# A change to a kernel

A Trainium2 kernel in raw Bass. Each change is traced through the code before it is run; then its result is given, and at the end why.

## The inputs

From the reference program:

~~~python
D_MODEL = 1024
BATCH = 1
SEQ = 256
DEPTH = 1
DEC_BATCH = 1
DEC_SEQ = 512
PAST_LEN = 128
MIX_WIDTH = D_MODEL
HG_HEADS = 4
HG_KEY_DIM = 128
HG_VAL_DIM = (MIX_WIDTH // 2) // HG_HEADS
HG_FWIDTH = HG_HEADS * HG_KEY_DIM
HG_WIDTH = HG_HEADS * HG_VAL_DIM
HG_CHUNK = 64
DA_HEADS = 4
DA_QK_DIM = 64
DA_VAL_DIM = 2 * DA_QK_DIM
DA_QK_WIDTH = DA_HEADS * 2 * DA_QK_DIM
DA_WIDTH = DA_HEADS * DA_VAL_DIM
ROT_DIM = DA_QK_DIM // 4
ROPE_THETA = 500000.0
Q_BLOCK = 128
N_EXPERTS = 16
CAPACITY_FACTOR = 2
D_FF = 2816
NORM_EPS = 1e-6
IN_WIDTHS = (HG_FWIDTH, HG_FWIDTH, HG_FWIDTH, HG_WIDTH, HG_WIDTH, DA_QK_WIDTH, DA_QK_WIDTH, DA_WIDTH)
IN_WIDTH = HG_FWIDTH * 3 + HG_WIDTH * 2 + DA_QK_WIDTH * 2 + DA_WIDTH
kernel_name = "hymba_hgrn2_diffattn_ec_moe_encoder"
_drawn_inputs = setup_inputs
def setup_inputs(seed: int = 0) -> dict:
    key = jax.random.key(seed)
    ks = jax.random.split(key, 20)
    def nrm(k, shape, scale):
        return jax.random.normal(k, shape, jnp.float32) * scale
    def gain(k, shape):
        return 1.0 + 0.02 * jax.random.normal(k, shape, jnp.float32)
    return {
        "x_prompt": nrm(ks[0], (BATCH, SEQ, D_MODEL), 1.0),
        "x_sample": nrm(ks[1], (DEC_BATCH, DEC_SEQ, D_MODEL), 1.0),
        "norm1_w": gain(ks[2], (DEPTH, D_MODEL)),
        "w_in": nrm(ks[3], (DEPTH, D_MODEL, IN_WIDTH), D_MODEL ** -0.5),
        "hg_lb_fwd": nrm(ks[4], (DEPTH + 1, HG_FWIDTH), 0.1),
        "hg_lb_bwd": nrm(ks[5], (DEPTH + 1, HG_FWIDTH), 0.1),
        "hg_norm_w": gain(ks[6], (DEPTH, HG_VAL_DIM)),
        "q_norm_w": gain(ks[7], (DEPTH, DA_QK_DIM)),
        "k_norm_w": gain(ks[8], (DEPTH, DA_QK_DIM)),
        "lambda_q1": nrm(ks[9], (DEPTH, DA_QK_DIM), 0.1),
        "lambda_k1": nrm(ks[10], (DEPTH, DA_QK_DIM), 0.1),
        "lambda_q2": nrm(ks[11], (DEPTH, DA_QK_DIM), 0.1),
        "lambda_k2": nrm(ks[12], (DEPTH, DA_QK_DIM), 0.1),
        "subln_w": gain(ks[13], (DEPTH, DA_VAL_DIM)),
        "w_out": nrm(ks[14], (DEPTH, MIX_WIDTH, D_MODEL), MIX_WIDTH ** -0.5),
        "norm2_w": gain(ks[15], (DEPTH, D_MODEL)),
        "router_w": nrm(ks[16], (DEPTH, D_MODEL, N_EXPERTS), D_MODEL ** -0.5),
        "w1": nrm(ks[17], (DEPTH, N_EXPERTS, D_MODEL, D_FF), D_MODEL ** -0.5),
        "w3": nrm(ks[18], (DEPTH, N_EXPERTS, D_MODEL, D_FF), D_MODEL ** -0.5),
        "w2": nrm(ks[19], (DEPTH, N_EXPERTS, D_FF, D_MODEL), D_FF ** -0.5),
    }
def setup_inputs(seed=0):
    import zlib
    import numpy as np
    out = dict(_drawn_inputs(seed))
    spreads = {}
    factors = {'hg_lb_fwd': 8.0,
     'hg_lb_bwd': 8.0,
     'hg_norm_w': 4.407,
     'q_norm_w': 3.783,
     'k_norm_w': 4.399,
     'lambda_q1': 5.688,
     'lambda_k1': 8.0,
     'subln_w': 3.867,
     'norm2_w': 4.108,
     'lambda_q2': 7.163,
     'lambda_k2': 8.0}
    for name, (base, spread) in spreads.items():
        noise = np.random.default_rng([zlib.crc32(name.encode()), seed]).standard_normal(out[name].shape)
        drawn = base * np.exp(spread * noise) if base else spread * noise
        out[name] = __import__('jax').numpy.asarray(drawn.astype(out[name].dtype))
    for name, factor in factors.items():
        out[name] = (out[name] * factor).astype(out[name].dtype)
    return out
~~~

## The kernel

This version passes the check below. Parts that the changes do not touch are left out, as marked.

~~~python
from contextlib import ExitStack
import numpy as np
import concourse.bass as bass
from concourse import mybir
F32 = mybir.dt.float32
F32R = mybir.dt.float32r
U32 = mybir.dt.uint32
U8 = mybir.dt.uint8
ALU = mybir.AluOpType
ACT = mybir.ActivationFunctionType
AX = mybir.AxisListType
P = 128
D = 1024
KT = D // P
PROMPT, SAMPLE = 256, 512
T = PROMPT + SAMPLE
TILES = T // P
PROMPT_TILES = PROMPT // P
HEADS = 4
HW = HEADS * P
EPS = 1e-6
QK_DIM = 64
LAM_INIT = 0.2
HC = 256
PIECES = 8 * HW // HC
FM_PIECES = 3 * HW // HC
ORDER = [2, 3, 4, 5, 0, 1]
SAMPLE_TILES = 4
FIRST_TILE = [2, 2, 2, 2, 0, 0]
KEY_TILES = [4, 4, 4, 4, 2, 2]
FM_UNITS = 3 * HEADS
TM_UNITS = (PIECES - FM_PIECES) * TILES
COLUMNS = [0, 1, 2, 3, 4, 5, 10, 11, 12, 13, 6, 7, 8, 9, 14, 15]
QK_UNITS = 4 * TILES
QK_HALVES = QK_UNITS // 3
QK_BUFS = 3
# ... lines 37 to 43 left out
KEY_BUFS = 3
# ... lines 45 to 50 left out
ATT_UNITS = TILES * HEADS
GLA_AT = 1
OUT_AT = 11
# ... lines 54 to 65 stand in the diff
GROUPS = [(0, SAMPLE_TILES), (SAMPLE_TILES, TILES)]
FF = 2816
# ... lines 68 to 73 left out
SLOTS = CAP_P + CAP_S
BLOCK_W = [1024, 1024, 768]
BLOCK_AT = [0, 1024, 2048]
# ... lines 77 to 92 left out
def build(nc, x, norm1, w_in, lbf, lbb, hgw, qw, kw, lams, subw, w_out, norm2, rw, w1, w3, w2,
          ident_d, masks_d, cos_d, sin_d, out, tm_d, qk_d, xt_d):
    perm = ExitStack()
    def sb(stack, name, shape, dt=F32, side="left"):
        return stack.enter_context(nc.sbuf_tensor(name, shape, dt, side=side))
    def sem(name):
        return perm.enter_context(nc.semaphore(name))
    ident = sb(perm, "ident", [P, P])
    norm_w = sb(perm, "head_norm_w", [P, 2])
# ... lines 102 to 119 left out
    head_ss = sb(perm, "head_ss", [P, TILES, 8])
    head_rstd = sb(perm, "head_rstd", [P, TILES, 8])
    stat2 = sb(perm, "stat2", [P, TILES])
    rstd2 = sb(perm, "rstd2", [P, TILES])
    neg_max = sb(perm, "neg_max", [P, ATT_UNITS, 2])
# ... lines 125 to 140 left out
    mixed = sb(mixed_stack, "mixed", [P, TILES, D])
# ... lines 142 to 149 left out
    before = ExitStack()
# ... lines 151 to 168 left out
    probs = [sb(att, f"probs{i}", [P, 2, 512], side="right") for i in range(PROBS)]
    probs_t = [sb(att, f"probs_t{i}", [P, 512], side="right") for i in range(2)]
    kdec_tm = [sb(att, f"kdec_tm{i}", [P, HW], side="right") for i in range(KDEC_BUFS)]
    wo_raw = [sb(att, f"wo_raw{i}", [P, D], side="right") for i in range(2)]
# ... lines 173 to 175 left out
    qt, kt_ = [[[qk_t_of[g, m, h] for h in range(HEADS)] for g in range(2)] for m in range(2)]
    att.close()
    outp = ExitStack()
    woh, wol = [None] * KT, [None] * KT
# ... lines 180 to 185 left out
    hg = [sb(outp, f"hg{i}", [P, HW]) for i in range(2)]
    w_out_parts(range(WO_EARLY, KT))
    x_again = [sb(outp, f"x_again{i}", [P, D]) for i in range(2)]
    mth = [sb(outp, f"mix_high{i}", [P, KT, P], F32R) for i in range(2)]
    mtl = [sb(outp, f"mix_low{i}", [P, KT, P], F32R) for i in range(2)]
# ... lines 191 to 220 left out
    pair = [perm.enter_context(nc.psum_tensor(f"pair{i}", [P, 1024], F32)) for i in range(4)]
    PA, PB, PC, PD = pair
# ... lines 223 to 278 left out
    ex_done = sem("score_exp")
    pd_v = sem("probs_v")
    pd_rdy = sem("probs_ready")
    pt_mm = sem("probs_transposed")
# ... lines 283 to 291 left out
    o_std = sem("out_std")
    o_v = sem("out_v")
    o_eps = sem("out_eps_squares")
# ... lines 295 to 303 stand in the diff
    mtl_done = sem("mix_low_done")
    wo_mm = sem("wo_mm")
    h_done = sem("h_done")
# ... lines 307 to 344 left out
    def tile(t):
        return slice(t * P, (t + 1) * P)
# ... lines 347 to 354 left out
        return bass.AP(at.tensor, at.offset + t0, [list(at.ap[0]), [2 * m, n // (2 * m)], [T + m, 2], [1, m]])
    def split_slot_free(hc):
# ... lines 357 to 363 stand in the diff
    def mix_bank():
        return PC[:, :].rearrange("p (k n) -> p k n", k=KT)
    def h_bank(half):
        return PD[:, half * 512:(half + 1) * 512].rearrange("p (k n) -> p k n", k=4)
    def chunk_view(buf, c):
        k, n = (UP[c][3], BLOCK_W[UP[c][0]]) if c < len(UP) else (W2_KT[c - len(UP)], D)
        return buf[:, 0:k * n].rearrange("p (k n) -> p k n", k=k)
    def chunk_size(c):
        return UP[c][3] * BLOCK_W[UP[c][0]] if c < len(UP) else W2_KT[c - len(UP)] * D
    def load_piece(sp, hc):
        c0 = COLUMNS[hc] * HC
        sp.dma_start(raw_w[:, :, :], w_in[:, c0:c0 + HC].rearrange("(k p) n -> p k n", p=P)).then_inc(w_in_sem[hc % 2], 16)
    def load_heads(sp, g):
        c0 = (PROMPT, 0)[g]
        for h in range(HEADS):
            for dst, row in ((kt_[g][h], HEADS + h), (qt[g][h], h)):
                sp.dma_start(dst[:, :], qk_d[row * P:(row + 1) * P, c0:c0 + WIDTHS[g]]).then_inc(qkt_in[g], 16)
# ... lines 381 to 383 left out
    def load_chunk(sp, e, c, ahead=0):
# ... lines 385 to 395 left out
    def _(sp):
        with nc.allow_non_contiguous_dma(reason="small constants in a transposed layout"):
            for i, t in enumerate(ORDER):
# ... lines 399 to 421 left out
            for n in range(TM_UNITS + 9):
# ... lines 423 to 430 left out
                if QK_UNITS <= n < TM_UNITS:
                    m = n - QK_UNITS
                    c0 = (COLUMNS[FM_PIECES + n // TILES] - FM_PIECES) * HC
                    sp.wait_ge(stage_full, m + 1)
                    sp.dma_start(tm_d[tile(n % TILES), c0:c0 + HC], stage[m % STAGES][:, :]).then_inc(stage_out[m % STAGES], 16)
                if n >= 8 and (n - 8) % 3 == 0 and (n - 8) // 3 < QK_HALVES:
                    q = (n - 8) // 3
                    piece, half = divmod(q, 2)
                    rows = qk_d[bass.ds((piece // 2 * HEADS + piece % 2 * 2) * P, 2 * P), half * 3 * P:(half + 1) * 3 * P]
                    sp.wait_ge(qk_ev, q + 1)
                    sp.dma_start(rows.rearrange("(j p) n -> p j n", p=P),
# ... lines 442 to 447 left out
            load_values(sp, 0)
            load_heads(sp, 1)
# ... lines 450 to 456 stand in the diff
            sp.wait_ge(kd_t, len(STATE_UNITS))
            for i in range(2):
                sp.dma_start(hg[i][:, :], tm_d[tile(ORDER[i]), HW:2 * HW]).then_inc(hg_in[i], 16)
            for k in range(2, WO_EARLY + 1):
                load_w_out(k)
            sp.wait_ge(go_mm, TILES)
            for i in range(2):
                sp.dma_start(x_again[i][:, :], x[tile(ORDER[i]), :]).then_inc(xa_in[i], 16)
            for k in range(WO_EARLY + 1, KT):
                load_w_out(k)
            sp.wait_ge(sc_mm, ATT_UNITS)
            sp.dma_start(norm2_bc[:, :], norm2.partition_broadcast(P)).then_inc(norm2_in, 16)
            sp.dma_start(rw_sb[:, :, :], rw.rearrange("(k p) e -> p k e", p=P)).then_inc(norm2_in, 16)
# ... lines 470 to 476 stand in the diff
                if t + 3 < TILES:
                    load_hg(t + 3)
                if t >= 1:
                    load_chunk(sp, 0, t - 1)
                sp.wait_ge(h_done, t + 1)
                sp.dma_start(out[tile(ORDER[t]), :], mixed[:, t, :]).then_inc(h_out[t], 16)
                if t + 2 < TILES:
                    sp.dma_start(x_again[t % 2][:, :], x[tile(ORDER[t + 2]), :]).then_inc(xa_in[t % 2], 16)
                if t >= 1:
                    sp.wait_ge(xt_done, t)
                    sp.dma_start(xt_d[tile(ORDER[t - 1]), :], mixed[:, t - 1, :]).then_inc(xt_out, 16)
            sp.wait_ge(xt_done, TILES)
            sp.dma_start(xt_d[tile(ORDER[TILES - 1]), :], mixed[:, TILES - 1, :]).then_inc(xt_out, 16)
# ... lines 490 to 503 left out
    def _(pe):
        def split_mm(dst, a_high, a_low, b_high, b_low, first, last):
            pe.matmul(dst, a_high, b_high, start=first, stop=False)
            pe.matmul(dst, a_high, b_low, start=False, stop=False)
            return pe.matmul(dst, a_low, b_high, start=False, stop=last)
        pe.wait_ge(ident_in, 16)
        def transpose_x(i):
# ... lines 511 to 513 left out
            for k in range(KT):
                mm = pe.transpose(pair[2 + i % 2][:, tile(k)], x_scaled[:, ORDER[i], tile(k)], ident[:, :])
            mm.then_inc(x_t, 1)
        def feature_major(u, part):
            hc = u // 2
            d0, d1, x0, x1, tiles = ((0, SAMPLE, PROMPT, T, SAMPLE_TILES), (512, 512 + PROMPT, 0, PROMPT, TILES))[part]
            cols = slice((u % 2) * P, (u % 2 + 1) * P)
# ... lines 521 to 530 left out
            for k in range(KT):
                mm = split_mm(pair[u % 2][:, d0:d1], wh[hc % 2][:, k, cols], wl[hc % 2][:, k, cols],
# ... lines 533 to 535 left out
        def keep_clock(bank, n):
            for _ in range(n):
                pe.matmul(bank[:, 0:P], ident[:, :], ident[:, :], start=True, stop=True)
# ... lines 539 to 562 left out
        def pairs_of_level(i):
# ... lines 564 to 575 left out
            for t in range(TILES):
                at = dst[:, t // 3 * 512 + t % 3 * P:t // 3 * 512 + t % 3 * P + P]
                query = q_fm[:, h, tile(t)] if step <= 1 else across(gate, h, m, t)
                mm = pe.matmul(at, key_mix[i % KEY_BUFS][:, tile(t)], query, start=True, stop=True)
            mm.then_inc(lu_mm, 1)
        def transpose_qk(q):
# ... lines 582 to 584 left out
            for j in range(2):
                for i in range(3):
                    mm = pe.transpose(PD[:, tile(3 * j + i)], qk_raw[q % QK_BUFS][:, i, tile(j)], ident[:, :])
# ... lines 588 to 595 left out
        def transpose_kdec(w):
# ... lines 597 to 602 left out
            for h in range(HEADS):
                mm = pe.transpose(KDEC[:, tile(h)], keys[:, h, d, tile(t)], ident[:, :])
            mm.then_inc(kd_t, 1)
        def updates(w):
# ... lines 607 to 612 left out
            for h in range(HEADS):
                mm = pe.matmul(GLA[:, tile(h)], kdec_tm[w % KDEC_BUFS][:, tile(h)], v_tm[:, t, tile(h)], start=True, stop=True)
            mm.then_inc(u_mm, 1)
        def hgrn_out(i):
            t = ORDER[i]
# ... lines 618 to 622 left out
            for h in range(HEADS):
# ... lines 624 to 628 left out
                for j, (a, b) in enumerate(terms):
                    mm = pe.matmul(GLA[:, tile(h)], a, b, start=j == 0, stop=j == len(terms) - 1)
            mm.then_inc(go_mm, 1)
        def scores(a):
            i, h = divmod(a, HEADS)
            n = KEY_TILES[i] * P
            g = 0 if i < SAMPLE_TILES else 1
# ... lines 636 to 647 stand in the diff
            pe.wait_ge(pd_rdy, a + 1)
            if a == 0:
# ... lines 650 to 652 left out
            for k in range(KEY_TILES[a // HEADS]):
                mm = pe.transpose(PT[:, tile(k)], probs[a % PROBS][:, 0, tile(k)], ident[:, :])
            mm.then_inc(pt_mm, 1)
        def values(a):
# ... lines 657 to 660 left out
            if a == SAMPLE_TILES * HEADS:
# ... lines 662 to 664 left out
            for k in range(KEY_TILES[i]):
                mm = pe.matmul(PV[:, tile(h)], probs_t[a % 2][:, tile(k)],
# ... lines 667 to 673 stand in the diff
                pe.wait_ge(mtl_done, t)
            if t >= 2:
                pe.wait_ge(lg_ev, t - 1)
            for k in range(KT):
                mm = pe.transpose(PC[:, tile(k)], mixed[:, t, tile(k)], ident[:, :])
            mm.then_inc(mt_mm, 1)
        def transpose_h(t):
            pe.wait_ge(h_done, t + 1)
            if t == 0:
                pe.wait_ge(pt_ev, ATT_UNITS)
# ... lines 684 to 687 left out
            if t == SAMPLE_TILES:
                pe.wait_ge(top_v[0], 1)
            for k in range(KT):
                mm = pe.transpose(PD[:, tile(k)], mixed[:, t, tile(k)], ident[:, :])
            mm.then_inc(ht_mm, 1)
        def logits(t):
            pe.wait_ge(ht_a, t + 1)
            pe.wait_ge(ht_v, t + 1)
            pe.wait_ge(mtl_done, min(t + 2, TILES))
# ... lines 697 to 700 left out
            for k in range(KT):
                mm = pe.matmul(LOGITS, xtt[t % 2][:, k, :], rw_sb[:, k, :], start=k == 0, stop=k == KT - 1)
            mm.then_inc(lg_mm, 1)
        def transpose_affinity(g):
            t0, t1 = GROUPS[g]
            pe.wait_ge(rt_ready, g + 1)
            for t in range(t0, t1):
                mm = pe.transpose(PD[0:EXPERTS, tile(t - t0)], aff[:, t, :], ident[:, :])
# ... lines 709 to 722 stand in the diff
                logits(t - 1)
            if t + 1 < TILES and k == 5:
                transpose_mix(t + 1)
            if t == SAMPLE_TILES and k == 6:
                transpose_affinity(0)
            for half in range(2):
                cols = slice(half * 512, (half + 1) * 512)
                mm = split_mm(pair[t % 2][:, cols], mth[t % 2][:, k, :], mtl[t % 2][:, k, :],
                              woh[k][:, cols], wol[k][:, cols], k == 0, k == KT - 1)
            if k == KT - 1:
                mm.then_inc(wo_mm, 1)
# ... lines 734 to 741 stand in the diff
                transpose_probs(a - 2)
            if 0 <= a - GLA_AT - 1 < len(STATE_UNITS):
                updates(a - GLA_AT - 1)
            if 0 <= a - OUT_AT < TILES:
# ... lines 746 to 758 stand in the diff
        pe.wait_ge(h_sq, TILES - 1)
        keep_clock(PA, 8)
        transpose_h(TILES - 1)
        keep_clock(PA, 2)
# ... lines 763 to 765 left out
        pe.transpose(PB[0:CAP_S, 0:16], slot_token[0][:, :], ident[0:EXPERTS, 0:EXPERTS])
        pe.transpose(PB[0:SLOTS, 16:32], slot_token[1][:, :], ident[0:EXPERTS, 0:EXPERTS])
        pe.transpose(PB[0:SLOTS, 32:48], slot_gate[:, :], ident[0:EXPERTS, 0:EXPERTS])
        pe.transpose(PB[0:CAP_S, 48:64], top[0][:, :], ident[0:EXPERTS, 0:EXPERTS]).then_inc(slots_t, 1)
        TB = (PC[:, 0:512], PC[:, 512:1024])
        def transpose_rows(j, value):
            if j == 0:
                pe.wait_ge(xe_in, value)
            for k in range(4):
                mm = pe.transpose(TB[j][:, k * SLOTS:(k + 1) * SLOTS], xe[:, tile(4 * j + k)],
                                  ident[0:SLOTS, 0:SLOTS])
            mm.then_inc(t_mm, 1)
        pe.wait_ge(route_done, 2)
        keep_clock(PA, 12)
# ... lines 780 to 782 left out
        def expert(e, last):
            for c in range(CHUNKS):
                pe.wait_ge(cl_done, e * CHUNKS + (c + 1))
                hi, lo = chunk_view(ch[c % SPLIT], c), chunk_view(cl[c % SPLIT], c)
                if c < len(UP):
# ... lines 788 to 795 left out
                    for k in range(n):
                        for c0 in range(0, BLOCK_W[b], 512):
                            cols = slice(c0, min(c0 + 512, BLOCK_W[b]))
                            mm = split_mm((PA, PB)[m][:, cols], xeh[:, k0 + k, :], xel[:, k0 + k, :],
                                          hi[:, k, cols], lo[:, k, cols], k0 + k == 0, k0 + k == KT - 1)
                else:
# ... lines 802 to 813 left out
                    for k, half in order:
                        kk = W2_AT[j] + k
                        cols = slice(half * 512, (half + 1) * 512)
                        mm = split_mm(PD[:, cols], hid_h[:, kk, :], hid_l[:, kk, :],
# ... lines 818 to 837 left out
    def _(act):
# ... lines 839 to 910 left out
        def qk_root(q):
            piece, half = divmod(q, 2)
            own = (slice(None), slice(3 * half, 3 * half + 3), slice(4 * piece, 4 * piece + 4))
# ... lines 914 to 919 left out
        def mix_keys(i):
# ... lines 921 to 927 left out
            act.activation(key_mix[i % KEY_BUFS][:, :].rearrange("p (b s m) -> p b s m", s=2, m=m),
                           across(keys, h, m), ACT.Copy).then_inc(key_mixed, 1)
# ... lines 930 to 939 left out
        def evac_kdec(w):
# ... lines 941 to 943 left out
            act.activation(kdec_tm[w % KDEC_BUFS][:, :], KDEC, ACT.Copy).then_inc(kd_ev, 1)
        def evac_gla(i):
            act.wait_ge(go_mm, i + 1)
            act.activation(mixed[:, i, 0:512], GLA, ACT.Copy).then_inc(go_ev, 1)
        def evac_attention(i):
            act.wait_ge(pv_mm, HEADS * (i + 1))
            act.activation(mixed[:, i, 512:1024], PV, ACT.Copy).then_inc(ao_ev, 1)
        def attention_squares(i):
            act.wait_ge(o_red, i)
            act.wait_ge(ao_ev, i + 1)
            act.activation(sq_o[:, 512:1024], mixed[:, i, 512:1024], ACT.Square).then_inc(o_sq, 1)
        def exponentials(a):
            n = KEY_TILES[a // HEADS] * P
            act.wait_ge(mx_done, a + 1)
# ... lines 958 to 964 stand in the diff
            n = KEY_TILES[a // HEADS] * P
            act.wait_ge(pt_mm, a + 1)
            if a >= 2:
                act.wait_ge(pv_mm, a - 1)
            act.activation(probs_t[a % 2][:, 0:n], PT[:, 0:n], ACT.Copy).then_inc(pt_ev, 1)
        def w_out_high(k):
            act.wait_ge(wo_in[k % 2], 16 * (k // 2 + 1))
            act.wait_ge(kd_t, len(STATE_UNITS))
            act.activation(woh[k][:, :], wo_raw[k % 2][:, :], ACT.Copy).then_inc(woh_done, 1)
        def mix_high(t):
            act.wait_ge(mt_mm, t + 1)
            if t >= 2:
                act.wait_ge(wo_mm, t - 1)
            for i in range(2):
# ... lines 979 to 984 stand in the diff
                evac_attention(done)
                if done >= SAMPLE_TILES - 1:
                    attention_squares(done)
            if a < ATT_UNITS:
                exponentials(a)
            if 2 <= a < ATT_UNITS + 2:
# ... lines 991 to 995 left out
            if 0 <= a - WO_AT < WO_EARLY:
                w_out_high(a - WO_AT)
# ... lines 998 to 1010 stand in the diff
        def h_first_half(t):
            act.wait_ge(ht_mm, t + 1)
            if t >= 2:
                act.wait_ge(lg_mm, t - 1)
            act.activation(xtt[t % 2][:, 0:4, :], h_bank(0), ACT.Copy).then_inc(ht_a, 1)
        def h_both_halves(t):
            act.wait_ge(ht_mm, t + 1)
            act.wait_ge(lg_mm, t - 1)
            for half, done in enumerate((ht_a, ht_v)):
                act.activation(xtt[t % 2][:, 4 * half:4 * half + 4, :], h_bank(half), ACT.Copy).then_inc(done, 1)
        def h_root(t):
            act.wait_ge(h_mean, t + 1)
            act.activation(rstd2[:, t:t + 1], stat2[:, t:t + 1], ACT.Sqrt).then_inc(h_std, 1)
        def logits(t):
            act.wait_ge(lg_mm, t + 1)
            act.activation(logit[:, t, :], LOGITS, ACT.Copy).then_inc(lg_ev, 1)
        def router_exp(g):
            t0, t1 = GROUPS[g]
            act.wait_ge(rt_v, 7 * g + 3)
# ... lines 1030 to 1036 stand in the diff
                h_both_halves(t)
            else:
                h_first_half(t)
            h_root(t)
            if t in (SAMPLE_TILES - 1, TILES - 1):
                exp_table()
            logits(t)
            if t == SAMPLE_TILES - 1:
                router_exp(0)
            if t + 2 < TILES:
                mix_high(t + 2)
        router_exp(1)
        TB = (PC[:, 0:512], PC[:, 512:1024])
        def rows_high(j, value):
            act.wait_ge(t_mm, value)
            act.activation(xeh[:, 4 * j:4 * j + 4, 0:SLOTS], TB[j][:, 0:4 * SLOTS].rearrange("p (k n) -> p k n", k=4),
                           ACT.Copy).then_inc(th_done, 1)
        def chunk_high(e, c):
# ... lines 1055 to 1057 left out
            act.activation(ch[c % SPLIT][:, 0:n], ring[c % RING][:, 0:n], ACT.Copy).then_inc(ch_done, 1)
        def expert(e, last):
            for cc in range(2, CHUNKS + 2):
# ... lines 1061 to 1063 left out
                if c < len(UP) and c == LAST[UP[c][0], 0]:
                    b = UP[c][0]
                    act.wait_ge(used, e * CHUNKS + (c + 1 + SPLIT))
                    act.activation(hid[:, BLOCK_AT[b]:BLOCK_AT[b] + BLOCK_W[b]], PA[0:SLOTS, 0:BLOCK_W[b]],
# ... lines 1068 to 1076 left out
                if c == CHUNKS - 1:
# ... lines 1078 to 1082 left out
                    for half in range(2):
                        cols = slice(half * 512, (half + 1) * 512)
                        if last and half == 1:
                            act.wait_ge(used, e * CHUNKS + (CHUNKS + SPLIT))
                        ins = act.activation(y_sb[:, cols], PD[0:SLOTS, cols], ACT.Copy, scale=gates[:, bass.ds(e, 1)])
# ... lines 1088 to 1100 left out
    def _(dve):
# ... lines 1102 to 1236 left out
        def merge(i):
# ... lines 1238 to 1246 left out
            else:
                mask = masks[:, NL - step, :].unsqueeze(1).unsqueeze(1).to_broadcast([P, 2, 3, P])
                ins = dve.copy_predicated(dst, mask, src)
# ... lines 1250 to 1262 left out
        def qk_norm(q):
# ... lines 1264 to 1267 left out
            rows = qk_raw[q % QK_BUFS][:, :, :].rearrange("p t (g n) -> p t g n", n=QK_DIM)
# ... lines 1269 to 1276 left out
            for r, (a, b) in enumerate(((x1, c_b), (x2, s_b), (x2, c_b), (x1, s_b))):
                ins = dve.tensor_tensor(rope_t[:, r, :, :, :], a, b, ALU.mult)
# ... lines 1279 to 1300 left out
        def state(w):
# ... lines 1302 to 1311 left out
            for h in range(HEADS):
                ins = dve.scalar_tensor_tensor(out=states[:, w, tile(h)], in0=states[:, old, tile(h)],
                                               scalar=chunk_decay[:, h, 1 - d, t:t + 1], in1=src[:, tile(h)],
# ... lines 1315 to 1323 stand in the diff
            dve.wait_ge(ex_done, a + 1)
            dve.reciprocal(exp_r[:, a, 0:1], exp_sum[:, a, 1:2]).then_inc(pd_v, 1)
            dve.wait_ge(pd_v, 2 * a + 1)
            dve.scalar_tensor_tensor(out=exp_r[:, a, 1:2], in0=exp_sum[:, a, 0:1], scalar=neg_lam[:, 0:1],
                                     in1=exp_r[:, a, 0:1], op0=ALU.mult, op1=ALU.mult).then_inc(pd_v, 1)
            dve.wait_ge(pd_v, 2 * a + 2)
# ... lines 1330 to 1336 stand in the diff
            dve.wait_ge(g_red, tiles.stop)
            dve.scalar_tensor_tensor(out=eps_sq[:, tiles, :], in0=sums, scalar=EPS, in1=sums,
                                     op0=ALU.mult, op1=ALU.mult).then_inc(o_eps, 1)
            dve.tensor_scalar(head_ss[:, tiles, 0:4], head_ss[:, tiles, 0:4], 1.0 / P, EPS, ALU.mult, ALU.add)
# ... lines 1341 to 1347 stand in the diff
        def mix(t):
            dve.wait_ge(hg_in[t % 2], 16 * (t // 2 + 1))
            for h in range(HEADS):
                dve.scalar_tensor_tensor(out=mixed[:, t, tile(h)], in0=mixed[:, t, tile(h)], scalar=head_rstd[:, t, h:h + 1],
                                         in1=hg[t % 2][:, tile(h)], op0=ALU.mult, op1=ALU.mult)
            o = mixed[:, t, 512:1024].rearrange("p (g n) -> p g n", n=P)
            dve.tensor_tensor(o, o, head_rstd[:, t, 4:8].unsqueeze(2).to_broadcast([P, 4, P]), ALU.mult).then_inc(mix_rdy, 1)
        def mix_low(t):
            dve.wait_ge(mth_done, t + 1)
            for i in range(2):
                own = slice(4 * i, 4 * i + 4)
                ins = dve.scalar_tensor_tensor(out=mtl[t % 2][:, own, :], in0=mix_bank()[:, own, :], scalar=norm_w[:, i:i + 1],
                                               in1=mth[t % 2][:, own, :].bitcast(F32), op0=ALU.mult, op1=ALU.subtract)
# ... lines 1361 to 1367 stand in the diff
                              AX.X, ALU.add).then_inc(o_red, 1)
        for a in range(ATT_UNITS + 4):
            if a < ATT_UNITS:
                score_max(a)
            if 1 <= a <= ATT_UNITS:
# ... lines 1373 to 1375 left out
            if 0 <= a - OUT_AT - 2 < TILES:
                i = a - OUT_AT - 2
# ... lines 1378 to 1401 stand in the diff
        dve.memset(slot_gate[:, :], 0.0)
        dve.memset(slot_token[1][:, :], 0.0).then_inc(slots_v, 1)
        def residual(t):
            dve.wait_ge(wo_mm, t + 1)
            dve.wait_ge(xa_in[t % 2], 16 * (t // 2 + 1))
            dve.tensor_tensor(mixed[:, t, :], pair[t % 2][:, :], x_again[t % 2][:, :], ALU.add).then_inc(h_done, 1)
        def h_second_half(t):
            dve.wait_ge(ht_mm, t + 1)
            if t >= 2:
                dve.wait_ge(lg_mm, t - 1)
            dve.tensor_copy(xtt[t % 2][:, 4:8, :], h_bank(1)).then_inc(ht_v, 1)
        def h_mean_square(t):
            dve.wait_ge(h_sq, t + 1)
            dve.tensor_scalar(stat2[:, t:t + 1], stat2[:, t:t + 1], 1.0 / D, EPS, ALU.mult, ALU.add).then_inc(h_mean, 1)
# ... lines 1416 to 1418 left out
        def moe_rows(t):
# ... lines 1420 to 1422 left out
            dve.scalar_tensor_tensor(out=mixed[:, t, :], in0=mixed[:, t, :], scalar=rstd2[:, t:t + 1],
                                     in1=norm2_bc[:, :], op0=ALU.mult, op1=ALU.mult).then_inc(xt_done, 1)
        def router_logits(g):
            t0, t1 = GROUPS[g]
            own = logit[:, t0:t1, :]
            dve.wait_ge(lg_ev, t1)
            dve.tensor_reduce(lmax[:, t0:t1], own, AX.X, ALU.max).then_inc(rt_v, 1)
            dve.wait_ge(rt_v, 7 * g + 1)
            dve.tensor_tensor(own, own, lmax[:, t0:t1].unsqueeze(2).to_broadcast([P, t1 - t0, EXPERTS]),
                              ALU.subtract).then_inc(rt_v, 1)
            dve.wait_ge(rt_v, 7 * g + 2)
            dve.wait_ge(h_rstd, t1)
            dve.tensor_tensor(own, own, rstd2[:, t0:t1].unsqueeze(2).to_broadcast([P, t1 - t0, EXPERTS]),
                              ALU.mult).then_inc(rt_v, 1)
        def router_affinity(g):
            t0, t1 = GROUPS[g]
            dve.wait_ge(rt_exp, g + 1)
            dve.tensor_reduce(lsum[:, t0:t1], lexp[:, t0:t1, :], AX.X, ALU.add).then_inc(rt_v, 1)
# ... lines 1441 to 1443 left out
            dve.tensor_tensor(aff[:, t0:t1, :], lexp[:, t0:t1, :],
                              lsum[:, t0:t1].unsqueeze(2).to_broadcast([P, t1 - t0, EXPERTS]), ALU.mult).then_inc(rt_ready, 1)
# ... lines 1446 to 1452 left out
        def top_tokens(g, r):
            cols = slice(8 * r, 8 * r + 8)
            dve.wait_ge(top_v[g], 3 * r + 2)
            dve.max_index(top_i[g][:, cols], top[g][:, cols], aff_t[g][r % 2][:, :]).then_inc(top_v[g], 1)
            if r + 1 < CAPS[g] // 8:
                dve.match_replace(aff_t[g][(r + 1) % 2][:, :], top[g][:, cols], aff_t[g][r % 2][:, :], -2.0).then_inc(top_v[g], 1)
        def top_round(g, r):
# ... lines 1460 to 1466 stand in the diff
                h_second_half(t)
            h_mean_square(t)
            h_reciprocal(t)
            if t == SAMPLE_TILES - 1:
# ... lines 1471 to 1473 left out
            if t + 3 < TILES:
                mix(t + 3)
            if t + 2 < TILES:
                mix_low(t + 2)
            if t < SAMPLE_TILES - 1:
                moe_rows(t)
        t = SAMPLE_TILES
# ... lines 1481 to 1519 left out
        for half in range(2):
            for rows, col in ((slice(0, CAP_S), 0), (slice(CAP_S, SLOTS), 16)):
                ins = dve.tensor_scalar(token_last[rows, half:half + 1], PB[rows, col + EXPERTS - 1:col + EXPERTS],
                                        2.0, float(half), ALU.mult, ALU.add)
        ins.then_inc(route_done, 1)
        TB = (PC[:, 0:512], PC[:, 512:1024])
# ... lines 1526 to 1534 left out
        def expert(e, last):
            for cc in range(2, CHUNKS + 2):
# ... lines 1537 to 1539 left out
                if c < len(UP) and c == LAST[UP[c][0], 1]:
                    b = UP[c][0]
                    own = hid[:, BLOCK_AT[b]:BLOCK_AT[b] + BLOCK_W[b]]
# ... lines 1543 to 1545 left out
                if c in HID_AT:
# ... lines 1547 to 1549 left out
                    dve.tensor_tensor(hid_l[:, k0:k0 + n, 0:SLOTS], TB[g][:, 0:n * SLOTS].rearrange("p (k n) -> p k n", k=n),
                                      hid_h[:, k0:k0 + n, 0:SLOTS].bitcast(F32), ALU.subtract).then_inc(tl_done, 1)
# ... lines 1552 to 1563 left out
    def _(pool):
# ... lines 1565 to 1568 left out
        def gla_squares(i):
# ... lines 1570 to 1572 left out
            pool.tensor_tensor(sq_o[:, 0:512], mixed[:, i, 0:512], mixed[:, i, 0:512], ALU.mult).then_inc(g_sq, 1)
        def attention_squares(i):
            pool.wait_ge(ao_ev, i + 1)
            if i >= 1:
                pool.wait_ge(o_red, i)
            pool.tensor_tensor(sq_o[:, 512:1024], mixed[:, i, 512:1024], mixed[:, i, 512:1024], ALU.mult).then_inc(o_sq, 1)
# ... lines 1579 to 1585 stand in the diff
                w_out_low(a - WO_AT)
            if a >= HEADS + 3 and (a - 3) % HEADS == 0 and (a - 3) // HEADS < SAMPLE_TILES:
# ... lines 1588 to 1595 left out
        for e in range(EXPERTS):
# ... lines 1597 to 1600 left out
            if e + 1 < EXPERTS:
                pool.indirect_dma_start(out=out, out_offset=bass.IndirectOffsetOnAxis(ap=token[:, e:e + 1], axis=0),
                                        in_=y_sb[:, :], in_offset=None, bounds_check=T - 1,
                                        compute_op=ALU.add).then_inc(y_out, 16)
# ... lines 1605 to 1608 left out
        for half in range(2):
            cols = slice(half * 512, (half + 1) * 512)
            pool.wait_ge(y_ev, EXPERTS + 1 + half)
            pool.indirect_dma_start(out=halves, out_offset=bass.IndirectOffsetOnAxis(ap=token_last[:, half:half + 1], axis=0),
                                    in_=y_sb[:, cols], in_offset=None, bounds_check=2 * T - 1,
                                    compute_op=ALU.add).then_inc(y_out, 16)
# ... lines 1615 to 1617 left out
def constants():
    ident = np.eye(P, dtype=np.float32)
# ... lines 1620 to 1628 left out
def kernel(**inputs):
# ... lines 1630 to 1632 left out
    ident, masks, cos, sin = constants()
# ... lines 1634 to 1650 left out
    qk_d = nc.dram_tensor("queries_and_keys", (2 * HEADS * P, T), F32).ap()
# ... lines 1652 to 1655 left out
~~~

## The check

Each version is built for the chip and then run in the instruction-level simulator with its race detector on. The run must end, and the outputs must be finite and agree with the reference within bounds. A version can fail by a data race, a semaphore race, a deadlock, NaN or inf, wrong values, a read of memory that it has not written, or a refusal by the build. The simulator fills memory that was never written with NaN and refuses most reads of bytes that still belong to an earlier tile.

## Change 1, to the kernel above

~~~diff
--- before.py
+++ after.py
@@ -54,12 +54,14 @@
 WO_EARLY = 5
 WO_AT = 10
 WO_LATE_AT = {18: 5, 20: 6, 22: 7}
-NORM_AT = 20
-MIX_AT = 24
-FILL_AT = range(SAMPLE_TILES * HEADS + 1, MIX_AT)
-FILL = 2
+WO_LOW_AT = {19: 5, 21: 6, 23: 7}
+NORM_TILES = [slice(0, 2), slice(2, TILES)]
+NORM_AT = 14
+EARLY_MIX = NORM_TILES[0].stop
+EARLY_MIX_AT = {14: 0, 16: 1}
+MIX_AT = 17
+FIRST_OUT_AT = 19
 FIRST_FILL = {1: 10, 3: 7}
-WO_LOW_AT = 19
 PROBS = 3
 KDEC_BUFS = 2
 EXPERTS = 16
@@ -295,9 +297,12 @@
     wo_in = [sem(f"wo_in{i}") for i in range(2)]
     woh_done = sem("wo_high_done")
     wol_done = sem("wo_low_done")
+    wol_late = sem("last_wo_low_done")
     xa_in = [sem(f"x_again_in{i}") for i in range(2)]
     hg_in = [sem(f"hg_in{i}") for i in range(2)]
     mix_v = sem("mix_v")
+    early_hg = sem("early_gates_applied")
+    early_mix = sem("early_mix_ready")
     mix_rdy = sem("mix_ready")
     mt_mm = sem("mix_transposed")
     mth_done = sem("mix_high_done")
@@ -357,7 +362,22 @@
         old = hc - 2
         return (fm_mm, 2 * old + 2) if old < FM_PIECES else (tm_mm, TILES * (old - FM_PIECES + 1))
     def scores_of(a):
-        return pair[a % 2]
+        n = KEY_TILES[a // HEADS] * P
+        if a < SAMPLE_TILES * HEADS:
+            bank, c0 = pair[(a + 1) % 2], 0
+        else:
+            bank, c0 = PB, (a % 2) * n
+        return bank[:, :].rearrange("p (c n) -> p c n", c=2)[:, :, c0:c0 + n]
+    def wait_mixed(engine, t):
+        if t < EARLY_MIX:
+            engine.wait_ge(early_mix, t + 1)
+        else:
+            engine.wait_ge(mix_rdy, t - EARLY_MIX + 1)
+    def wait_w_out_low(engine, k):
+        if k < WO_EARLY:
+            engine.wait_ge(wol_done, k + 1)
+        else:
+            engine.wait_ge(wol_late, k - WO_EARLY + 1)
     KDEC, GLA = PC[:, 0:512], PC[:, 512:1024]
     PV, PT = PD[:, 0:512], PD[:, 512:1024]
     LOGITS = PC[:, 512:512 + EXPERTS]
@@ -450,7 +470,7 @@
             load_values(sp, 1)
             def load_w_out(k):
                 if k >= 2:
-                    sp.wait_ge(wol_done, k - 1)
+                    wait_w_out_low(sp, k - 2)
                 sp.dma_start(wo_raw[k % 2][:, :], w_out[tile(k), :]).then_inc(wo_in[k % 2], 16)
             load_w_out(0)
             load_w_out(1)
@@ -470,7 +490,7 @@
             with nc.allow_non_contiguous_dma(reason="one vector in a transposed layout"):
                 sp.dma_start(norm2_t[:, :], norm2.rearrange("(k p) -> p k", p=P)).then_inc(norm2_in, 16)
             def load_hg(t):
-                sp.wait_ge(mix_rdy, t - 1)
+                wait_mixed(sp, t - 2)
                 sp.dma_start(hg[t % 2][:, :], tm_d[tile(ORDER[t]), HW:2 * HW]).then_inc(hg_in[t % 2], 16)
             load_hg(2)
             for t in range(TILES):
@@ -636,12 +656,12 @@
             if a < 2:
                 pe.wait_ge(lu_ev, len(LUS))
             else:
-                pe.wait_ge(ex_done, a - 1)
+                pe.wait_ge(ex_done, min(a - 1, SAMPLE_TILES * HEADS - 1) if a <= SAMPLE_TILES * HEADS + 1 else a - 1)
             if a == GROUPS[g][0] * HEADS:
                 pe.wait_ge(qkt_in[g], 32 * HEADS)
             for c in range(2):
                 rows = slice(c * QK_DIM, (c + 1) * QK_DIM)
-                mm = pe.matmul(scores_of(a)[:, c * 512:c * 512 + n], qt[g][h][rows, tile(ORDER[i] - FIRST_TILE[i])],
+                mm = pe.matmul(scores_of(a)[:, c, :], qt[g][h][rows, tile(ORDER[i] - FIRST_TILE[i])],
                                kt_[g][h][rows, 0:n], start=True, stop=True)
             mm.then_inc(sc_mm, 1)
         def transpose_probs(a):
@@ -667,7 +687,7 @@
                                av[:, FIRST_TILE[i] + k, tile(h)], start=k == 0, stop=k == KEY_TILES[i] - 1)
             mm.then_inc(pv_mm, 1)
         def transpose_mix(t):
-            pe.wait_ge(mix_rdy, t + 1)
+            wait_mixed(pe, t)
             if t == 0:
                 pe.wait_ge(go_ev, TILES)
             else:
@@ -709,14 +729,13 @@
             mm.then_inc(rt_t, 1)
         def w_out_step(t, k):
             if k == 0:
-                if t == 0:
-                    pe.wait_ge(ex_done, ATT_UNITS)
-                    keep_clock(PB, 10)
+                if t < 2:
+                    pe.wait_ge(ex_done, (SAMPLE_TILES * HEADS, ATT_UNITS)[t])
                 pe.wait_ge(mtl_done, t + 1)
                 if t >= 2:
                     pe.wait_ge(h_sq, t - 1)
             if t == 0:
-                pe.wait_ge(wol_done, k + 1)
+                wait_w_out_low(pe, k)
             if t >= 1 and k == 1:
                 transpose_h(t - 1)
             if t >= 1 and k == 3:
@@ -734,8 +753,6 @@
         for a in range(ATT_UNITS + 3):
             if a < ATT_UNITS:
                 scores(a)
-            if a in FILL_AT:
-                keep_clock(KDEC, FILL)
             if 0 <= a - GLA_AT < len(STATE_UNITS):
                 transpose_kdec(a - GLA_AT)
             if 2 <= a < ATT_UNITS + 2:
@@ -746,13 +763,12 @@
                 hgrn_out(a - OUT_AT)
             if a == MIX_AT:
                 transpose_mix(0)
-            if a > MIX_AT:
-                for k in range(2 * (a - MIX_AT - 1), 2 * (a - MIX_AT)):
-                    w_out_step(0, k)
+            if 0 <= a - FIRST_OUT_AT < KT:
+                w_out_step(0, a - FIRST_OUT_AT)
             if a >= 3:
                 values(a - 3)
-        for t in range(TILES):
-            for k in range(4 if t == 0 else 0, KT):
+        for t in range(1, TILES):
+            for k in range(KT):
                 w_out_step(t, k)
         pe.wait_ge(wo_mm, TILES)
         pe.sem_inc(used, SPLIT)
@@ -958,7 +974,7 @@
             if a >= PROBS:
                 act.wait_ge(pt_mm, a - PROBS + 1)
             for c in range(2):
-                ins = act.activation(probs[a % PROBS][:, c, 0:n], scores_of(a)[:, c * 512:c * 512 + n], ACT.Exp,
+                ins = act.activation(probs[a % PROBS][:, c, 0:n], scores_of(a)[:, c, :], ACT.Exp,
                                      bias=neg_max[:, a, c:c + 1], accum_out=exp_sum[:, a, c:c + 1])
             ins.then_inc(ex_done, 1)
         def evac_probs(a):
@@ -979,6 +995,10 @@
                 ins = act.activation(mth[t % 2][:, 4 * i:4 * i + 4, :], mix_bank()[:, 4 * i:4 * i + 4, :], ACT.Copy,
                                      scale=norm_w[:, i:i + 1])
             ins.then_inc(mth_done, 1)
+        def head_root(group):
+            own = NORM_TILES[group]
+            act.wait_ge(o_v, 2 * group + 1)
+            act.activation(head_rstd[:, own, :], head_ss[:, own, :], ACT.Sqrt).then_inc(o_std, 1)
         for a in range(ATT_UNITS + 4):
             done = (a - 3) // HEADS - 1 if a >= HEADS + 3 and (a - 3) % HEADS == 0 else None
             if done is not None:
@@ -998,13 +1018,13 @@
             if a in WO_LATE_AT:
                 act.wait_ge(go_mm, TILES)
                 w_out_high(WO_LATE_AT[a])
-            if a == MIX_AT + 1:
+            if a == MIX_AT:
                 mix_high(0)
+            if a == FIRST_OUT_AT + 6:
+                mix_high(1)
             if a == NORM_AT:
-                act.wait_ge(o_v, 1)
-                act.activation(head_rstd[:, 0:4, :], head_ss[:, 0:4, :], ACT.Sqrt).then_inc(o_std, 1)
-        act.wait_ge(o_v, 3)
-        act.activation(head_rstd[:, 4:6, :], head_ss[:, 4:6, :], ACT.Sqrt).then_inc(o_std, 1)
+                head_root(0)
+        head_root(1)
         def h_squares(t):
             act.wait_ge(h_done, t + 1)
             act.activation(pair[t % 2][:, :], mixed[:, t, :], ACT.Square, accum_out=stat2[:, t:t + 1]).then_inc(h_sq, 1)
@@ -1030,7 +1050,6 @@
             act.activation(lexp[:, t0:t1, :], logit[:, t0:t1, :], ACT.Exp).then_inc(rt_exp, 1)
         def exp_table():
             act.activation(rstd1[:, 0:1], stat1[:, 0:1], ACT.Exp, scale=0.0)
-        mix_high(1)
         for t in range(TILES):
             h_squares(t)
             if t in (SAMPLE_TILES - 1, SAMPLE_TILES):
@@ -1315,9 +1334,8 @@
                                                op0=ALU.mult, op1=ALU.add)
             ins.then_inc(s_done, 1)
         def score_max(a):
-            n = KEY_TILES[a // HEADS] * P
             dve.wait_ge(sc_mm, a + 1)
-            dve.tensor_reduce(neg_max[:, a, :], scores_of(a)[:, :].rearrange("p (c n) -> p c n", c=2)[:, :, 0:n],
+            dve.tensor_reduce(neg_max[:, a, :], scores_of(a),
                               AX.X, ALU.max, negate=True).then_inc(mx_done, 1)
         def difference(a):
             n = KEY_TILES[a // HEADS] * P
@@ -1330,7 +1348,7 @@
             dve.scalar_tensor_tensor(out=probs[a % PROBS][:, 0, 0:n], in0=probs[a % PROBS][:, 1, 0:n], scalar=exp_r[:, a, 1:2],
                                      in1=probs[a % PROBS][:, 0, 0:n], op0=ALU.mult, op1=ALU.add).then_inc(pd_rdy, 1)
         def mean_squares(group):
-            tiles = (slice(0, 4), slice(4, 6))[group]
+            tiles = NORM_TILES[group]
             n = tiles.stop - tiles.start
             sums = exp_sum[:, tiles.start * HEADS:tiles.stop * HEADS, 0].rearrange("p (t h) -> p t h", h=HEADS)
             dve.wait_ge(o_red, tiles.stop)
@@ -1341,7 +1359,8 @@
             dve.wait_ge(o_eps, group + 1)
             dve.scalar_tensor_tensor(out=head_ss[:, tiles, 4:8], in0=head_ss[:, tiles, 4:8], scalar=1.0 / P,
                                      in1=eps_sq[:, tiles, :], op0=ALU.mult, op1=ALU.add).then_inc(o_v, 1)
-        def reciprocal_std(tiles, group):
+        def reciprocal_std(group):
+            tiles = NORM_TILES[group]
             dve.wait_ge(o_std, group + 1)
             dve.reciprocal(head_rstd[:, tiles, :], head_rstd[:, tiles, :]).then_inc(o_v, 1)
             dve.wait_ge(o_v, 2 * group + 2)
@@ -1361,7 +1380,7 @@
             ins.then_inc(mtl_done, 1)
         def w_out_low(k):
             dve.wait_ge(woh_done, k + 1)
-            dve.tensor_tensor(wol[k][:, :], wo_raw[k % 2][:, :], woh[k][:, :].bitcast(F32), ALU.subtract).then_inc(wol_done, 1)
+            dve.tensor_tensor(wol[k][:, :], wo_raw[k % 2][:, :], woh[k][:, :].bitcast(F32), ALU.subtract).then_inc(wol_late, 1)
         def attention_reduce(i):
             dve.wait_ge(o_sq, i + 1)
             dve.tensor_reduce(head_ss[:, i, 4:8], sq_o[:, 512:1024].rearrange("p (g n) -> p g n", n=P),
@@ -1378,24 +1397,21 @@
                 dve.wait_ge(g_sq, i + 1)
                 dve.tensor_reduce(head_ss[:, i, 0:4], sq_o[:, 0:512].rearrange("p (g n) -> p g n", n=P),
                                   AX.X, ALU.add).then_inc(g_red, 1)
-            if a >= 2 * HEADS and a % HEADS == 0:
-                attention_reduce(a // HEADS - 2)
+            if a >= 2 * HEADS + 2 and (a - 2) % HEADS == 0:
+                attention_reduce((a - 2) // HEADS - 2)
             if a == NORM_AT:
                 mean_squares(0)
             if a == NORM_AT + 1:
-                reciprocal_std(slice(0, 4), 0)
-                mix(0)
-            if a == NORM_AT + 2:
-                mix(1)
-            if a == WO_LOW_AT:
-                w_out_low(WO_EARLY)
+                reciprocal_std(0)
             if a == MIX_AT + 1:
                 mix_low(0)
-                w_out_low(WO_EARLY + 1)
-                w_out_low(WO_EARLY + 2)
+            if a in WO_LOW_AT:
+                w_out_low(WO_LOW_AT[a])
+            if a == FIRST_OUT_AT + 7:
+                mix_low(1)
         attention_reduce(TILES - 1)
         mean_squares(1)
-        reciprocal_std(slice(4, 6), 1)
+        reciprocal_std(1)
         dve.wait_ge(norm2_in, 48)
         dve.tensor_tensor(rw_sb[:, :, :], rw_sb[:, :, :], norm2_t[:, :].unsqueeze(2).to_broadcast([P, KT, EXPERTS]),
                           ALU.mult).then_inc(rw_done, 1)
@@ -1460,7 +1476,6 @@
             top_values(g, r)
             top_tokens(g, r)
         mix(2)
-        mix_low(1)
         for t in range(SAMPLE_TILES):
             residual(t)
             if t < SAMPLE_TILES - 1:
@@ -1579,7 +1594,18 @@
         def w_out_low(k):
             pool.wait_ge(woh_done, k + 1)
             pool.tensor_tensor(wol[k][:, :], wo_raw[k % 2][:, :], woh[k][:, :].bitcast(F32), ALU.subtract).then_inc(wol_done, 1)
+        def mix(t):
+            pool.wait_ge(o_v, 2)
+            pool.wait_ge(hg_in[t % 2], 16)
+            own = mixed[:, t, 0:512]
+            pool.tensor_tensor(own, own, hg[t % 2][:, :], ALU.mult).then_inc(early_hg, 1)
+            pool.wait_ge(early_hg, t + 1)
+            heads = mixed[:, t, :].rearrange("p (g n) -> p g n", n=P)
+            pool.tensor_tensor(heads, heads, head_rstd[:, t, :].unsqueeze(2).to_broadcast([P, 2 * HEADS, P]),
+                               ALU.mult).then_inc(early_mix, 1)
         for a in range(ATT_UNITS + 4):
+            if a in EARLY_MIX_AT:
+                mix(EARLY_MIX_AT[a])
             if 0 <= a - OUT_AT < TILES:
                 gla_squares(a - OUT_AT)
             if 0 <= a - WO_AT < WO_EARLY:
~~~

### Trace

**Step 1. The hunks, in order.**
- Constants: `NORM_TILES` is tiles 0-1 and 2-5, `NORM_AT` 14, `MIX_AT` 17, `FIRST_OUT_AT` 19. The fill constants used by `keep_clock(KDEC, FILL)` go.
- Semaphores `wol_late`, `early_hg`, `early_mix`.
- `scores_of` returns a [P, 2, n] view. Units 0-15 alternate PB/PA; units 16-23 all use PB, at column 0 or 256 of each of its two banks.
- `wait_mixed` and `wait_w_out_low` choose a semaphore by index; `load_w_out`, `load_hg`, `transpose_mix` and `w_out_step` use them.
- `scores`: its `ex_done` wait is capped for a = 17.
- `w_out_step(0, k)` moves to a = 19..26, still into PA; t = 1 waits for all exponentials.
- ACT: `head_root`, `mix_high(0)` at 17, `mix_high(1)` at 25.
- DVE: `attention_reduce` two trips later, `w_out_low` at 19, 21, 23, `mix_low` at 18 and 26; `mix(0)` and `mix(1)` leave.
- Pool: new `mix` at 14 and 16.

**Step 2. Are the norm statistics ready for trip 14?** DVE at a=14 runs `attention_reduce(1)`, after (0) at a=10. It needs `o_sq` 2. ACT evacuates attention tile 1 at a=11; pool's a=11 branch falls in its squares schedule, though its call is in left-out lines. `g_red` reaches 2 at a=14, since `i = a - OUT_AT - 2` is 1. `mean_squares(0)` then gives `o_v` 1. ACT `head_root(0)` at 14 waits for 1 and gives `o_std` 1. DVE `reciprocal_std(0)` at 15 gives `o_v` 2, and group 1 gives 3 and 4, matching `2 * group + 1`. No cycle appears.

**Step 3. Pool `mix`.** It waits `o_v` 2 and `hg_in[t % 2]` 16. The second load of that slot waits `early_mix`, so 16 can mean only the first. The gate product signals `early_hg`, and the head product waits on it. All operands are SBUF fp32, so GpSimd's ban on PSUM is not touched. The product equals the former `mixed * rstd * hg`, up to rounding. Pool at 14 waits for DVE 15, which needs `g_sq` 3 from pool 13, which is earlier. Pool `gla_squares(3)` follows `mix(0)` and nothing in DVE 15 needs it. This closes.

**Step 4. The split semaphores.** `wol_done` is now raised only by pool (k = 0..4) and `wol_late` only by DVE (5..7). `load_w_out(7)` waits `wait_w_out_low(5)`, that is `wol_late` 1, from DVE 19. ACT `w_out_high(7)` at 22 is later. `mix_rdy` starts with tile 2: `load_hg(4)` waits `wait_mixed(2)`, `mix_rdy` 1, and DVE `mix(2)` supplies it. No semaphore mixes producers here.

**Step 5. Does the early output projection deadlock?** PE 17 `transpose_mix(0)` needs `early_mix` 1 (pool 14) and `go_ev` 6. `hgrn_out(5)` is at PE 16. The trip of ACT's `evac_gla(5)` is in left-out lines; trips 16 or 17 both proceed, because exponentials(17) need only scores(17), already issued. ACT 17 `mix_high(0)`, DVE 18 `mix_low(0)`, PE 19 `w_out_step(0, 0)` form a forward chain. PE 24 (k=5) needs `wol_late` 1 from DVE 19 and issues `transpose_mix(1)`; ACT 25 and DVE 26 follow. PE's last trip is a=26, k=7, so k covers 0..7. ACT 19's `attention_squares(3)` needs `o_red` 3 from DVE 18, before any wait on ACT 19. Closed.

**Step 6. PA and PC.** PA is last read by unit 15's exponentials; `w_out_step(0, 0)` waits `ex_done` 16, which covers it. Each half accumulates in its own bank, and no later scores touch PA. `transpose_mix(0)` overwrites PC after `go_ev` 6; removing the KDEC fill takes no needed wait. Where `mth` and `mtl` overlay earlier buffers is in left-out lines, so it cannot be settled.

**Step 7. Units 16-23 share PB. Are the banks ordered?** PB is 1024 fp32, two banks of 512. For a=16, `c0 = (a % 2) * n` is 0: component 0 takes columns 0-255 of bank 0, component 1 the same of bank 1. For a=17, c0 is 256: columns 256-511 of the same two banks. All 128 partitions are used, hence every quadrant.

At a=16 the wait is `min(15, 15)` = 15: unit 14, PB's last reader, is done. Good. At a=17 it is `min(16, 15)` = 15 again. That says nothing of unit 16. PE's scores(17) then writes bank 0 and bank 1 while DVE `score_max(16)`, waiting only `sc_mm` 17, reads them, and while ACT `exponentials(16)` reads them.

**Step 8. Do other PE waits between scores(16) and scores(17) cover this?** `transpose_probs(14)` waits `pd_rdy` 15: DVE trip 15, before `score_max(16)`. `values(13)` concerns probabilities of unit 13. `hgrn_out(5)` needs its own inputs and the gated output bank, not unit 16's reads. None orders `score_max(16)` before scores(17).

**Step 9. A middle and the last trip.** At a=18 the wait is `ex_done` 17, so exponentials(16) are done. But unit 17 in columns 256-511 may still be under `score_max` or Exp while PE writes columns 0-255 of those banks. At a=23 the wait is 22, units 0..21 done; unit 22 may still be read. Every trip 17..23 has the overlap.

The bytes are disjoint and completed scores are not cleared by `start=True`, so a byte comparison would find nothing. The Trainium skill's PSUM page, however, says two engines on the same bank and quadrant collide even at disjoint columns, with wrong reads, and asks for ordering by bank × quadrant. Before the change, consecutive units lay in different pairs, so this overlap did not exist.

**Step 10. Weighing.** The semaphore counts, the loop order and the new pool operands hold. The fault met first is the unordered PE write of scores(17) into PB's banks against DVE and ACT reads of unit 16. No printed wait closes it; it is a PSUM bank conflict. The forecast is a data race of that kind. The doubt is whether the detector compares banks or only bytes, in which case the version would most likely run clean.

Verdict before the run: it fails with a data race (chance of passing: 36 in 100).

### Result

The version failed with a data race.

~~~text
PsumBankConflict: PSUM bank conflict (core 0): PE WRITE(pair1) and the earlier Activation READ(pair1) both use PSUM bank 2, partitions 0-31, and nothing orders them: the earlier instruction is Activation instruction #255 and engine PE is only synchronized with Activation instructions through #254.
Prior Instruction I-5890 : ACT Activation wait:S[probs_transposed]>=14 out=[dt.float32@probs1_set:[[1024, 128], [1, 256]], dt.float32@exp_sum_set+32:[[48, 128], [1, 1]]] in=[dt.float32@pair1_set:[[1024, 128], [1, 256]], dt.float32@neg_max_set+32:[[48, 128], [1, 1]], 1, 0] func=ActivationFunctionType.Exp 
Current Instruction I-3409 :  PE Matmult wait:S[score_exp]>=15 out=[dt.float32@pair1_set+256:[[1024, 128], [1, 256]]] in=[dt.float32@k_t11_set:[[256, 64], [1, 256]], dt.float32@q_t11_set:[[256, 64], [1, 128]]] start_tensor_calc=True stop_tensor_calc=True tile_size=(64, 128) tile_position=(0, 0) 
~~~

## Trying a fix

Step 7 found this fault. PE's write at `pair1_set+256` is `scores(17)`, whose wait is `score_exp` 15; the earlier Activation read from `pair1_set` is unit 16's first Exp. PE is synchronized only through Activation #254, and that Exp is #255. Step 9 extends it through trip 23.

~~~diff
--- before.py
+++ after.py
@@ -657,5 +657,5 @@
                 pe.wait_ge(lu_ev, len(LUS))
             else:
-                pe.wait_ge(ex_done, min(a - 1, SAMPLE_TILES * HEADS - 1) if a <= SAMPLE_TILES * HEADS + 1 else a - 1)
+                pe.wait_ge(ex_done, a if a > SAMPLE_TILES * HEADS else a - 1)
             if a == GROUPS[g][0] * HEADS:
                 pe.wait_ge(qkt_in[g], 32 * HEADS)
~~~

From unit 17 on, PE waits for the previous unit's Exp, which itself waited for `score_max`, so both readers have left PB. Unit 16 keeps count 15. `exponentials(a - 1)` needs only transposes up to unit `a - 4`, so no cycle appears. Using one bank per unit would put two row tiles into one bank. The remaining doubt is a hidden fault in the early mix, chiefly buffer overlays in left-out lines. Chance of passing: 72 in 100.

The patched version passed the check.

The pass confirms that `a` from unit 17 on orders PE's writes behind the reads of PB and leaves no deadlock in the simulator; the patched version was not run on a chip. It cures the fault and keeps the early projection in PA. From unit 17 on it gives up writing one unit's scores while the previous unit's are read. The forecast's "needs only transposes up to unit `a - 4`" is too narrow: `exponentials(a - 1)` also waits `mx_done` a.

## Why change 1 failed

The deciding rule is bank and partitions, not bytes; the Trainium skill's PSUM page states it. Before the change `pair[a % 2]` gave successive units different banks, and `ex_done` a - 1 covered unit a - 2, the same pair's last user. By that page a chip is harmed too whenever the accesses coincide: error 1004 and wrong reads (not run).

The trace in hindsight. Steps 7 and 8 decided it. Step 5 is false in "exponentials(17) need only scores(17), already issued": the code also waits `mx_done` 18 and `pt_mm` 17 - 3 + 1 = 15; neither changes the outcome. Step 8 judges `hgrn_out`, whose waits are partly left out; the message confirms that no order after ACT's read came from them. The result settles Step 10's doubt: the detector objects to disjoint columns of one bank. Step 2 and Step 6 rest partly on left-out lines. The patched version passed, so the check found no second fault behind this one.

To carry over. When results of successive units are packed into columns of one PSUM bank, check that accesses by different engines to the same bank and quadrant are ordered, reads and writes alike, because engines collide by bank and quadrant, not by bytes.
